# A change to a kernel

A Trainium2 kernel in Tile. Each change is traced through the code before it is run; then its result is given, and at the end why.

## The reference

~~~python
import jax, jax.numpy as jnp
from jax import lax
import numpy as np
D_MODEL = 1024
BATCH = 1
SEQ = 2048
DEPTH = 1
CHUNK = 64
Q_BLOCK = 128
N_HEADS = 8
D_LATENT = D_MODEL // 8
V_HEAD_DIM = 64
ATTN_WIDTH = N_HEADS * V_HEAD_DIM
IDX_HEADS = 8
IDX_DIM = 64
TOPK_MAX = 256
POOL_WINDOWS = (2, 4, 8, 16)
N_POOL_GROUPS = 4
POOL_WIDTH = D_MODEL // 2
POOL_GROUP = POOL_WIDTH // N_POOL_GROUPS
ROPE_THETA = 500000.0
ROPE_FRACTION = 4
D_FF = 11 * D_MODEL // 4
CONV_WIDTH = 3
LN_EPS = 1e-5
ALPHA = (2.0 * DEPTH) ** 0.25
BETA = (8.0 * DEPTH) ** -0.25
PROJ_SIZES = (N_HEADS * D_LATENT,
              D_LATENT,
              IDX_HEADS * IDX_DIM,
              IDX_HEADS,
              IDX_DIM,
              POOL_WIDTH,
              2 * D_MODEL)
PROJ_WIDTH = sum(PROJ_SIZES)
PROJ_SPLITS = tuple(int(v) for v in np.cumsum(PROJ_SIZES)[:-1])
kernel_name = "hybrid_sparse_pool_convffn_deepnorm"
def layer_norm(x, g, b):
    xf = x.astype(jnp.float32)
    mu = jnp.mean(xf, axis=-1, keepdims=True)
    var = jnp.mean(jnp.square(xf - mu), axis=-1, keepdims=True)
    return ((xf - mu) * lax.rsqrt(var + LN_EPS)).astype(x.dtype) * g + b
def rope_cos_sin(positions, dim):
    half = dim // ROPE_FRACTION // 2
    inv_freq = ROPE_THETA ** (-jnp.arange(half, dtype=jnp.float32) / half)
    ang = positions.astype(jnp.float32)[..., None] * inv_freq
    return jnp.cos(ang), jnp.sin(ang)
def apply_partial_rope(x, cos, sin):
    half = cos.shape[-1]
    r = 2 * half
    if x.ndim == 4:
        cos, sin = cos[:, :, None, :], sin[:, :, None, :]
    cos, sin = cos.astype(x.dtype), sin.astype(x.dtype)
    x1, x2 = x[..., :half], x[..., half:r]
    return jnp.concatenate([x1 * cos - x2 * sin, x2 * cos + x1 * sin, x[..., r:]], axis=-1)
def sparse_indexed_attention(q, k_lat, v_lat, q_idx, w_idx, k_idx):
    B, S, H, DL = q.shape
    topk = min(TOPK_MAX, S // 4)
    n_blocks = S // Q_BLOCK
    key_chunk = jnp.arange(S) // CHUNK
    attn_scale = DL ** -0.5
    idx_scale = IDX_DIM ** -0.5
    head_w_scale = IDX_HEADS ** -0.5
    gather = jax.vmap(lambda table, ids: table[ids])
    def one_block(blk):
        start = blk * Q_BLOCK
        qb = lax.dynamic_slice_in_dim(q, start, Q_BLOCK, axis=1)
        qib = lax.dynamic_slice_in_dim(q_idx, start, Q_BLOCK, axis=1)
        wib = lax.dynamic_slice_in_dim(w_idx, start, Q_BLOCK, axis=1)
        q_chunk = (start + jnp.arange(Q_BLOCK)) // CHUNK
        admissible = key_chunk[None, :] <= q_chunk[:, None]
        rel = jax.nn.relu(jnp.einsum('bqhd,bsd->bqhs', qib, k_idx).astype(jnp.float32) * idx_scale)
        idx_score = jnp.einsum('bqh,bqhs->bqs', wib.astype(jnp.float32) * head_w_scale, rel)
        idx_score = jnp.where(admissible[None], idx_score, -jnp.inf)
        _, sel = lax.top_k(idx_score, topk)
        valid = (sel // CHUNK) <= q_chunk[None, :, None]
        k_sel = gather(k_lat, sel)
        v_sel = gather(v_lat, sel)
        s = jnp.einsum('bqhd,bqkd->bqhk', qb, k_sel).astype(jnp.float32) * attn_scale
        s = jnp.where(valid[:, :, None, :], s, -jnp.inf)
        p = jax.nn.softmax(s, axis=-1).astype(v_sel.dtype)
        return jnp.einsum('bqhk,bqkd->bqhd', p, v_sel)
    out = lax.map(one_block, jnp.arange(n_blocks))
    return jnp.transpose(out, (1, 0, 2, 3, 4)).reshape(B, S, H, DL)
def multiscale_pool(u, w_pool, pool_scale):
    B, S, _ = u.shape
    cs = jnp.cumsum(u.astype(jnp.float32), axis=1)
    t = jnp.arange(S)
    means = []
    for g, w in enumerate(POOL_WINDOWS):
        csg = cs[..., g * POOL_GROUP:(g + 1) * POOL_GROUP]
        lagged = jnp.pad(csg, ((0, 0), (w, 0), (0, 0)))[:, :S]
        count = jnp.minimum(t + 1, w).astype(jnp.float32)[None, :, None]
        means.append((csg - lagged) / count)
    pooled = jnp.concatenate(means, axis=-1).astype(u.dtype) - u
    grouped = pooled.reshape(B, S, N_POOL_GROUPS, POOL_GROUP)
    mixed = jnp.einsum('bsgc,gcd->bsgd', grouped, w_pool).reshape(B, S, POOL_WIDTH)
    return mixed * pool_scale
def conv_ffn(x, conv_w, conv_b, w_up, w_down):
    h = x @ w_up
    h = lax.conv_general_dilated(h, conv_w[:, None, :], window_strides=(1,),
                                 padding=[(CONV_WIDTH - 1, 0)],
                                 dimension_numbers=('NWC', 'WIO', 'NWC'),
                                 feature_group_count=2 * D_FF) + conv_b
    gate, val = jnp.split(h, 2, axis=-1)
    return (jax.nn.silu(gate) * val) @ w_down
def setup_inputs(seed: int = 0) -> dict:
    key = jax.random.key(seed)
    ks = jax.random.split(key, 18)
    def nrm(k, shape, scale):
        return jax.random.normal(k, shape, jnp.float32) * scale
    x = nrm(ks[0], (BATCH, SEQ, D_MODEL), 1.0)
    offsets = jax.random.randint(ks[1], (BATCH, 1), 0, 4096, dtype=jnp.int32)
    positions = (offsets + jnp.arange(SEQ, dtype=jnp.int32)[None, :]).astype(jnp.int32)
    return {
        "x": x,
        "positions": positions,
        "w_in": nrm(ks[2], (DEPTH, D_MODEL, PROJ_WIDTH), D_MODEL ** -0.5),
        "w_uv": nrm(ks[3], (DEPTH, N_HEADS, D_LATENT, V_HEAD_DIM), D_LATENT ** -0.5),
        "w_attn_branch": nrm(ks[4], (DEPTH, ATTN_WIDTH, D_MODEL), ATTN_WIDTH ** -0.5),
        "w_pool": nrm(ks[5], (DEPTH, N_POOL_GROUPS, POOL_GROUP, POOL_GROUP), POOL_GROUP ** -0.5),
        "pool_scale": 1.0 + nrm(ks[6], (DEPTH, POOL_WIDTH), 0.1),
        "w_pool_branch": nrm(ks[7], (DEPTH, POOL_WIDTH, D_MODEL), POOL_WIDTH ** -0.5),
        "w_out": nrm(ks[8], (DEPTH, D_MODEL, D_MODEL), BETA * D_MODEL ** -0.5),
        "ln1_g": 1.0 + nrm(ks[9], (DEPTH, D_MODEL), 0.02),
        "ln1_b": nrm(ks[10], (DEPTH, D_MODEL), 0.02),
        "conv_w": nrm(ks[11], (DEPTH, CONV_WIDTH, 2 * D_FF), CONV_WIDTH ** -0.5),
        "conv_b": nrm(ks[12], (DEPTH, 2 * D_FF), 0.01),
        "w_ffn_up": nrm(ks[13], (DEPTH, D_MODEL, 2 * D_FF), D_MODEL ** -0.5),
        "w_ffn_down": nrm(ks[14], (DEPTH, D_FF, D_MODEL), BETA * D_FF ** -0.5),
        "ln2_g": 1.0 + nrm(ks[15], (DEPTH, D_MODEL), 0.02),
        "ln2_b": nrm(ks[16], (DEPTH, D_MODEL), 0.02),
    }
def reference(x, positions, w_in, w_uv, w_attn_branch, w_pool, pool_scale, w_pool_branch,
              w_out, ln1_g, ln1_b, conv_w, conv_b, w_ffn_up, w_ffn_down, ln2_g, ln2_b):
    B, S, _ = x.shape
    cos_q, sin_q = rope_cos_sin(positions, D_LATENT)
    cos_i, sin_i = rope_cos_sin(positions, IDX_DIM)
    for l in range(DEPTH):
        proj = x @ w_in[l]
        q, c_kv, q_idx, w_idx, k_idx, pool_in, gate_logits = jnp.split(proj, PROJ_SPLITS, axis=-1)
        q = apply_partial_rope(q.reshape(B, S, N_HEADS, D_LATENT), cos_q, sin_q)
        k_lat = apply_partial_rope(c_kv, cos_q, sin_q)
        q_idx = apply_partial_rope(q_idx.reshape(B, S, IDX_HEADS, IDX_DIM), cos_i, sin_i)
        k_idx = apply_partial_rope(k_idx, cos_i, sin_i)
        attn = sparse_indexed_attention(q, k_lat, c_kv, q_idx, w_idx, k_idx)
        attn = jnp.einsum('bshd,hde->bshe', attn, w_uv[l]).reshape(B, S, ATTN_WIDTH)
        branch_a = attn @ w_attn_branch[l]
        branch_b = multiscale_pool(pool_in, w_pool[l], pool_scale[l]) @ w_pool_branch[l]
        gate_a, gate_b = jnp.split(jax.nn.sigmoid(gate_logits), 2, axis=-1)
        mixed = (gate_a * branch_a + gate_b * branch_b) @ w_out[l]
        x = layer_norm(ALPHA * x + mixed, ln1_g[l], ln1_b[l])
        ffn = conv_ffn(x, conv_w[l], conv_b[l], w_ffn_up[l], w_ffn_down[l])
        x = layer_norm(ALPHA * x + ffn, ln2_g[l], ln2_b[l])
    return x
_drawn_inputs = setup_inputs
def setup_inputs(seed=0):
    import zlib
    import numpy as np
    out = dict(_drawn_inputs(seed))
    spreads = {}
    factors = {'ln1_g': 2.723, 'ln1_b': 2.801, 'conv_b': 8.0, 'ln2_g': 2.865, 'ln2_b': 2.858}
    for name, (base, spread) in spreads.items():
        noise = np.random.default_rng([zlib.crc32(name.encode()), seed]).standard_normal(out[name].shape)
        drawn = base * np.exp(spread * noise) if base else spread * noise
        out[name] = __import__('jax').numpy.asarray(drawn.astype(out[name].dtype))
    for name, factor in factors.items():
        out[name] = (out[name] * factor).astype(out[name].dtype)
    return out
~~~

## The kernel

This version passes the check below. Parts that the changes do not touch are left out, as marked.

~~~python
import math
from contextlib import ExitStack
import concourse.bass as bass
import concourse.tile as tile
from concourse import mybir
from concourse.masks import make_identity
from concourse._compat import with_exitstack
F32 = mybir.dt.float32
F32R = mybir.dt.float32r
BF16 = mybir.dt.bfloat16
F16 = mybir.dt.float16
I32 = mybir.dt.int32
AF = mybir.ActivationFunctionType
OP = mybir.AluOpType
PSUM = bass.MemoryType.PSUM
S, D = 2048, 1024
P = 128
NB = S // P
G = 512
NG = S // G
RB = G // P
DC = D // P
H, DL, VD = 8, 128, 64
IH, ID = 8, 64
TOPK = 256
PW = 512
WINDOWS = (2, 4, 8, 16)
HALO = 16
DFF = 2816
NF = DFF // P
EPS = 1e-5
ALPHA = 2.0 ** 0.25
C_Q, C_KV, C_IDX, C_POOL, C_GA, C_GB = 0, 1024, 1024, 1736, 2248, 3272
W_IDX = 712
ROT = 16
FREQS = [500000.0 ** (-i / ROT) for i in range(ROT)]
TWO_PI = (6.28125, 0.0019350051879882812, 3.019813448190689e-07, 1.0253376273028358e-11)
MAGIC = 12582912.0
PI32 = 3.1415925
NEG = -3e38
MASKED = -1e30
ULP = 0.6 * 2.0 ** -23
SCALE = DL ** -0.5
SPLIT = (0, 256, 448, 448, 640, 768, 896, 1024)
LAG = 2
LEAD = 2.5
SLACK = 3.0
NPRE = 2
OFF = (4,)
PB = 0
FW = ()
DG = 2
DQ = 0
MS = 'vector'
FIN = 1
GROUPS = ((0, 1), (2,), (3,))
P1AT = (2, 2)
P1N = 1
NFIRST = 1
FINE = "fine"
PAUSE = "pause"
GRAIN = 1
RATE = 0.75
CAP = 1.5
EARLY = 2
SWITCH = "A--"
NSH = (12, 4)
TAIL = ("DPP", "A--", "APV", "D--", "A--", "D--", "A--", "D--")
SCAN = 1.04
def drain(gen):
    for _ in gen:
        pass
class Clocks:
    def __init__(self):
        self.pe = self.dve = self.act = self.pool = 0.0
        self.work = {"dve": 0.0, "act": 0.0, "pool": 0.0}
    def slowest(self):
        return max(self.dve, self.act)
    def backlog(self):
        return self.slowest() - self.pe
class Paced:
    def __init__(self, engine, which, clocks):
        self._e, self._w, self._c = engine, which, clocks
    def __getattr__(self, name):
        f = getattr(self._e, name)
        if not callable(f) or name == "dma_start":
            return f
        def call(*args, **kw):
# ... lines 89 to 112 left out
    def __init__(self, nc, clocks):
        self.tensor = Paced(nc.tensor, "pe", clocks)
        self.vector = Paced(nc.vector, "dve", clocks)
        self.scalar = Paced(nc.scalar, "act", clocks)
        self.gpsimd = Paced(nc.gpsimd, "pool", clocks)
        self.sync = nc.sync
class Share:
    def __init__(self, gen, steps, of):
        self.gen, self.rate, self.credit, self.done = gen, steps / of, 0.0, False
    def tick(self):
        self.credit += self.rate
        while self.credit > 0 and not self.done:
            self.credit -= 1
            self.step()
    def step(self):
        try:
            next(self.gen)
        except StopIteration:
            self.done = True
    def flush(self):
        while not self.done:
            self.step()
class Weights:
    def __init__(self, k, specs, pool=True, first=False):
        self.k, self.specs, self.pool, self.first = k, specs, pool, first
        self.raw, self.parts, self.off = {}, {}, ()
    def load(self, i):
        if i < len(self.specs) and i not in self.raw:
            tiles = []
            for ap in self.specs[i]:
                t = self.k.raw(list(ap.shape))
                self.k.nc.sync.dma_start(t, ap)
                tiles.append(t)
            self.raw[i] = tiles
    def load_one(self, i, n):
        ap = self.specs[i][n]
        t = self.k.raw(list(ap.shape))
        self.k.nc.sync.dma_start(t, ap)
        return t
    def split(self, i, pool=None):
        pool = self.pool and i not in self.off if pool is None else pool
        if i < len(self.specs) and i not in self.parts:
            self.load(i)
            self.parts[i] = [self.k.split_new(t, pool=pool or self.first and (i, n) != (0, 0))
                             for n, t in enumerate(self.raw[i])]
            self.raw[i] = None
    def get(self, i, ahead=2):
        self.split(i)
        for j in range(1, ahead + 1):
            self.load(i + j)
        self.split(i + 1)
        return self.parts.pop(i)
class Kern:
    def __init__(self, ctx, tc, a, out):
# ... lines 167 to 169 left out
        self.const = ctx.enter_context(tc.tile_pool(name="const", bufs=1))
        self.big = ctx.enter_context(tc.tile_pool(name="big", bufs=42))
        self.mid = ctx.enter_context(tc.tile_pool(name="mid", bufs=8))
        self.sm = ctx.enter_context(tc.tile_pool(name="sm", bufs=4))
        self.p1 = ctx.enter_context(tc.tile_pool(name="p1", bufs=4, space=PSUM))
        self.p2 = ctx.enter_context(tc.tile_pool(name="p2", bufs=2, space=PSUM))
        self.dram = ctx.enter_context(tc.tile_pool(name="dram", bufs=1, space=bass.MemoryType.DRAM))
        self.n = 0
        self.credit = self.seen = 0.0
    def _name(self, s):
        self.n += 1
        return f"{s}{self.n}"
    def T(self, shape, dt=F32):
        return self.big.tile(shape, dt, tag="s4", name=self._name("b"))
    def raw(self, shape):
        return self.T(shape)
    def M(self, shape, dt=F32):
        return self.mid.tile(shape, dt, tag="s2", name=self._name("m"))
    def C(self, shape, dt=F32, name="c"):
        n = self._name(name)
        return self.const.tile(shape, dt, tag=n, name=n)
    def sml(self, shape, dt=F32, tag="t", bufs=None):
        return self.sm.tile(shape, dt, tag=tag, name=self._name(tag), bufs=bufs)
    def PS1(self, shape=(P, 512)):
        return self.p1.tile(list(shape), F32, tag="p1", name=self._name("p1_"))
    def PS2(self, shape=(P, 1024)):
        return self.p2.tile(list(shape), F32, tag="p2", name=self._name("p2_"))
    def DT(self, shape, dt=F32, name="d"):
        n = self._name(name)
        return self.dram.tile(shape, dt, tag=n, name=n)
    def split(self, hi, lo, src, pool=False):
        nc = self.nc
        if pool:
            nc.gpsimd.tensor_scalar(hi, src, 1.0, 1.0, op0=OP.mult, op1=OP.mult)
            nc.gpsimd.tensor_tensor(lo, src, hi.bitcast(F32), op=OP.subtract)
        else:
            nc.scalar.activation(hi, src, AF.Copy)
            nc.vector.tensor_tensor(lo, src, hi.bitcast(F32), op=OP.subtract)
    def split_new(self, src, pool=False):
        hi, lo = self.T(list(src.shape), F32R), self.T(list(src.shape), F32R)
        self.split(hi, lo, src, pool)
        return hi, lo
    def mm3(self, ps, ah, al, bh, bl, first, last):
        mm = self.nc.tensor.matmul
        mm(ps, ah, bh, start=first, stop=False)
        mm(ps, ah, bl, start=False, stop=False)
        mm(ps, al, bh, start=False, stop=last)
    def store(self, dst, src):
        self.stores.append((dst, src))
    def after(self, n, f):
        if n == 0:
            f()
        else:
            self.late.append([n, f])
    def flush(self):
        while self.late:
            self.late.pop(0)[1]()
# ... lines 227 to 249 left out
    def run_to_end(self, gen):
        for step in gen:
            self.turn(step)
    def settle(self):
        for _ in range(2):
            for dst, src in self.older:
                self.nc.sync.dma_start(dst, src)
            self.older, self.stores = self.stores, []
    def tables(self):
        nc = self.nc
        posf = self.M([NB, P])
        nc.vector.tensor_copy(posf, self.posi)
        inv = self.C([P, ROT], name="inv")
        for i, f in enumerate(FREQS):
            nc.gpsimd.memset(inv[:, i:i + 1], f)
        pp = self.PS1()
        nc.tensor.transpose(pp[:, :NB], posf, self.ident[:NB, :NB])
        pos = self.C([P, NB], name="pos")
        nc.vector.tensor_copy(pos, pp[:, :NB])
        self.cos = self.C([P, NB, ROT], name="cos")
        self.sin = self.C([P, NB, ROT], name="sin")
        n = NB * ROT
        ang = self.M([P, NB, ROT])
        nc.vector.tensor_tensor(ang, pos.unsqueeze(2).to_broadcast([P, NB, ROT]),
                                inv[:, None, :].to_broadcast([P, NB, ROT]), op=OP.mult)
        ang = ang.rearrange("p b r -> p (b r)")
        kf = self.M([P, n])
        for s in (2.0 ** 21, 2.0 ** 10, 1.0):
            nc.vector.tensor_scalar(kf, ang, 1.0 / (2 * math.pi * s), MAGIC, op0=OP.mult, op1=OP.add)
            nc.vector.tensor_scalar(kf, kf, MAGIC, None, op0=OP.subtract)
            for c in TWO_PI:
                nc.vector.scalar_tensor_tensor(ang, kf, -c * s, ang, op0=OP.mult, op1=OP.add)
        for tab, shift in ((self.sin, 0.0), (self.cos, math.pi / 2)):
            r = self.M([P, n])
            nc.vector.tensor_scalar(r, ang, shift, None, op0=OP.add)
            nc.vector.tensor_scalar(kf, r, PI32, -2 * math.pi, op0=OP.is_gt, op1=OP.mult)
            nc.vector.tensor_tensor(r, r, kf, op=OP.add)
            nc.vector.tensor_scalar(r, r, PI32, -PI32, op0=OP.min, op1=OP.max)
            nc.scalar.activation(tab.rearrange("p b r -> p (b r)"), r, AF.Sin)
        sc = self.M([4, P])
        nc.sync.dma_start(sc, self.a["pool_scale"].rearrange("o (g p) -> (o g) p", p=P))
        nc.tensor.transpose(pp[:, 16:20], sc, self.ident[:4, :4])
        nc.vector.tensor_copy(self.pscale, pp[:, 16:20])
        wp = self.T([P, 4, P])
        nc.sync.dma_start(wp, self.a["w_pool"][0].rearrange("g c d -> c g d"))
        self.wpool = self.C([P, 2, 4, P], F32R, name="wpool")
        self.split(self.wpool[:, 0], self.wpool[:, 1], wp)
    def setup(self):
        nc = self.nc
        self.ident = self.C([P, P], name="ident")
        make_identity(self.tc.nc, self.ident)
        self.mhalf = self.C([P, 1], name="mhalf")
        nc.gpsimd.memset(self.mhalf, -0.5)
        self.ws = self.C([P, NB, IH], name="ws")
        self.kst = self.C([P, S], F32R, name="kst")
        self.halo = self.C([P, 4, HALO], name="halo")
        nc.gpsimd.memset(self.halo, 0.0)
        self.rcount = self.C([P, HALO], name="rcount")
        for t in range(HALO):
            nc.gpsimd.memset(self.rcount[:, t:t + 1], 1.0 / (t + 1))
        self.pscale = self.C([P, 4], name="pscale")
        self.d_cv = [self.DT([G, DL], name="cv") for _ in range(NG)]
        self.d_xT = [[self.DT([P, 2, 2, G], name="xT") for _ in range(DC // 2)] for _ in range(NG)]
        self.d_qi = [self.DT([P, IH * ID], name="qi") for _ in range(NB)]
        self.d_kT = [self.DT([P, G], name="kT") for _ in range(NG)]
        self.d_q = [self.DT([P, H, G], name="q") for _ in range(NG)]
        self.d_gm = [self.DT([P, DC, 2, G], name="gm") for _ in range(NG)]
        self.d_msk = [self.DT([P, P * (b + 1)], BF16, name="msk") for b in range(NB)]
        self.d_at = [self.DT([P, 4, G], name="at") for _ in range(NG)]
        self.d_x1 = [self.DT([P, D], name="x1") for _ in range(NB)]
        self.I = {}
        w = self.a["w_in"][0]
        def cols(c0, n):
            v = w[:, c0:c0 + n].rearrange("(k p) c -> p k c", p=P)
            return [v[:, 0:4], v[:, 4:8]]
        wpb = self.a["w_pool_branch"][0].rearrange("(k p) c -> p k c", p=P)
        specs = []
        self.wi = Weights(self, [cols(C_IDX, 256), cols(C_IDX + 256, 256), cols(C_IDX + 512, 200)], pool=False,
                          first=True)
        for g in range(NG):
            specs += [cols(C_POOL + 256 * c, 256) for c in range(2)]
            specs += [cols(C_Q + 256 * c, 256) for c in range(4)]
            specs += [cols(C_GA + 256 * j, 256) for j in range(4)]
            for j in range(4):
                specs += [cols(C_GB + 256 * j, 256), [wpb[:, :, 256 * j:256 * j + 256]]]
        self.ab = Weights(self, specs)
        self.nab = len(specs) // NG
    def load_x(self, g, parts=1):
        self.xr[g] = [self.T([P, D]) for _ in range(RB)]
        self.load_x_part(g, 0, D // parts)
    def load_x_part(self, g, c0, c1):
        for rb, t in enumerate(self.xr[g]):
            self.nc.sync.dma_start(t[:, c0:c1], self.a["x"][0, (g * RB + rb) * P:(g * RB + rb + 1) * P, c0:c1])
    def transpose_rows(self, rows, out, banks=2):
        for c in range(DC // 2):
            if banks == 1:
                hi, lo = self.T([P, 2, G], F32R), self.T([P, 2, G], F32R)
                for i in range(2):
                    ps = self.PS1()
                    for rb in range(RB):
                        d0 = (2 * c + i) * P
                        self.nc.tensor.transpose(ps[:, rb * P:(rb + 1) * P], rows[rb][:, d0:d0 + P], self.ident)
                    self.split(hi[:, i], lo[:, i], ps)
                out.append((hi, lo))
# ... lines 354 to 356 left out
            for i in range(2):
                for rb in range(RB):
                    d0 = (2 * c + i) * P
                    self.nc.tensor.transpose(ps[:, i, rb * P:(rb + 1) * P], rows[rb][:, d0:d0 + P], self.ident)
            out.append(self.split_new(ps))
            yield 0.9
    def pre_transpose(self, g, pairs):
        out = []
        gen = self.transpose_rows(self.xr.pop(g), out)
        for _ in range(pairs):
            next(gen)
        self.early = (out, gen, pairs)
    def transpose_ahead(self, g, use):
        if self.early is None:
            self.pre_transpose(g, 1)
        (self.xt, gen, n), self.early = self.early, None
        for c in range(DC // 2):
            if c + 1 >= n:
                next(gen, None)
            use(c)
            for i, t in enumerate(self.xt[c]):
                self.store(self.d_xT[g][c][:, i], t.bitcast(F32))
            yield
    def load_parts(self, g, pairs):
        for c in pairs:
            parts = self.T([P, 2, G], F32R), self.T([P, 2, G], F32R)
            for i, t in enumerate(parts):
                self.nc.sync.dma_start(t.bitcast(F32), self.d_xT[g][c][:, i])
            self.xr.setdefault(g, []).append(parts)
    def proj_t(self, ps, w, c0, pairs=range(DC // 2)):
        for dc in (2 * c + i for c in pairs for i in range(2)):
            xh, xl = self.xt[dc // 2]
            wh, wl = w[dc // 4]
            i, j = dc % 2, dc % 4
            self.mm3(ps, wh[:, j, c0:c0 + P], wl[:, j, c0:c0 + P], xh[:, i], xl[:, i], dc == 0, dc == DC - 1)
            if i and dc + 1 < DC and (dc // 2) % GRAIN == GRAIN - 1:
                yield FINE
    def proj_r(self, ps, w, rb, n, pairs=range(DC // 2)):
        r = slice(rb * P, (rb + 1) * P)
        for dc in (2 * c + i for c in pairs for i in range(2)):
            xh, xl = self.xt[dc // 2]
            wh, wl = w[dc // 4]
            i, j = dc % 2, dc % 4
            self.mm3(ps, xh[:, i, r], xl[:, i, r], wh[:, j, :n], wl[:, j, :n], dc == 0, dc == DC - 1)
            if i and dc + 1 < DC and (dc // 2) % GRAIN == GRAIN - 1:
                yield FINE
# ... lines 403 to 421 left out
    def proj_index(self, g, done):
        nc = self.nc
        rows = [self.T([P, 704]) for _ in range(RB)]
        self.rows[g] = rows
        for c in range(3):
            if g == 0:
                self.wi_parts.append(self.wi.get(c))
            w = self.wi_parts[c]
            n = 256 if c < 2 else 200
            if c == 0:
                accs = [self.PS1() for _ in range(RB)]
                def use(pair):
                    for rb in range(RB):
                        drain(self.proj_r(accs[rb][:, :256], w, rb, 256, [pair]))
                yield from self.transpose_ahead(g, use)
                if g + 1 < NG:
                    self.load_x(g + 1)
                else:
                    self.ab.split(0)
                    self.load_parts(0, range(NFIRST))
            for rb in range(RB):
                if c == 0:
                    ps = accs[rb]
                else:
                    if (c, rb) == P1AT and g + 1 < NG:
                        self.pre_transpose(g + 1, P1N)
                    ps = self.PS1()
                    yield from self.proj_r(ps[:, :n], w, rb, n)
                b = g * RB + rb
                if c < 2:
                    nc.scalar.activation(rows[rb][:, c * 256:(c + 1) * 256], ps[:, :256], AF.Copy)
                else:
                    nc.scalar.activation(rows[rb][:, 512:640], ps[:, :128], AF.Copy)
                    nc.scalar.activation(rows[rb][:, 640:704], ps[:, 136:200], AF.Copy)
                    nc.scalar.activation(self.ws[:, b], ps[:, 128:136], AF.Copy, scale=IH ** -0.5)
                yield 2.6
            if c == 0 and g == 0:
                self.tables()
            if c == 1 and done:
                done()
    def finish_index(self, g):
        nc = self.nc
        rows = self.rows.pop(g)
        krs, kds = self.M([P, RB, DL]), self.M([P, RB, 2, ID])
        for rb in range(RB):
            b = g * RB + rb
            r = rows[rb]
            self.store(self.d_cv[g][rb * P:(rb + 1) * P, :], r[:, :DL])
            kr = krs[:, rb]
            self.rope((kr[:, 0:16], kr[:, 16:32]), (r[:, 0:16], r[:, 16:32]),
                      self.cos[:, b], self.sin[:, b], [P, ROT])
            nc.scalar.activation(kr[:, 32:], r[:, 32:DL], AF.Copy)
            v = r[:, 128:704].rearrange("p (h d) -> p h d", d=ID)
            cb = self.cos[:, b, ::2][:, None, :].to_broadcast([P, 9, 8])
            sb = self.sin[:, b, ::2][:, None, :].to_broadcast([P, 9, 8])
            self.rope((v[:, :, 0:8], v[:, :, 8:16]), (v[:, :, 0:8], v[:, :, 8:16]), cb, sb, [P, 9, 8])
            self.store(self.d_qi[b], r[:, 128:640])
            kd = kds[:, rb]
            nc.vector.tensor_copy(kd, r[:, 640:704][:, None, :].to_broadcast([P, 2, ID]))
        def transposes():
            self.keys(g, krs, kds)
        return transposes
    def keys(self, g, krs, kds):
# ... lines 485 to 487 left out
        for rb in range(RB):
            nc.tensor.transpose(pk[:, rb * P:(rb + 1) * P], krs[:, rb], self.ident)
            nc.tensor.transpose(pi[:, rb * P:(rb + 1) * P], kds[:, rb].rearrange("p a d -> p (a d)"), self.ident)
        kT = self.M([P, G])
        nc.scalar.activation(kT, pk, AF.Copy)
# ... lines 493 to 522 left out
    def store_q(self):
        g, c, rows = self.qpend.pop(0)
        for i in range(2):
            ps = self.PS1()
            for rb in range(RB):
                self.nc.tensor.transpose(ps[:, rb * P:(rb + 1) * P], rows[:, rb, i * DL:(i + 1) * DL], self.ident)
            t = self.M([P, G])
            self.nc.scalar.activation(t, ps, AF.Copy)
            self.nc.scalar.dma_start(self.d_q[g][:, 2 * c + i], t)
# ... lines 532 to 560 left out
        def first():
            nc.gpsimd.tensor_copy(self.halo[:, k], u[:, G:])
            add()
        def add():
            cur, s = st["cur"], st["s"]
            nxt = self.T([P, HALO + G])
            lo = HALO - (win - 2 * s)
            nc.gpsimd.tensor_tensor(nxt[:, lo:], cur[:, lo:], cur[:, lo - s:HALO + G - s], op=OP.add)
            st["cur"], st["s"] = nxt, 2 * s
        def last():
            add() if k else first()
            self.fins.append([FIN, less])
        def less():
            cur = st["cur"]
            p = self.M([P, G])
            nc.vector.scalar_tensor_tensor(p, cur[:, HALO:], 1.0 / win, u[:, HALO:], op0=OP.mult, op1=OP.subtract)
            if g == 0:
                t = self.sml([P, HALO], tag="head")
                nc.gpsimd.tensor_tensor(t[:, :win], cur[:, HALO:HALO + win], self.rcount[:, :win], op=OP.mult)
                nc.gpsimd.tensor_tensor(p[:, :win], t[:, :win], u[:, HALO:HALO + win], op=OP.subtract)
            t = self.T([P, 2, G], F32R)
            self.split(t[:, 0], t[:, 1], p)
            self.pooled.append(t)
        return [first] * (k > 0) + [add] * (k - 1) + [last]
    def lazy_step(self):
        for f in self.fins:
            f[0] -= 1
        if self.fins and self.fins[0][0] <= 0:
            self.fins.pop(0)[1]()
        if self.lazy:
            self.lazy.pop(0)()
# ... lines 592 to 604 left out
    def proj_gates(self, g):
# ... lines 606 to 618 left out
                def gate(dst=self.d_gm[g][:, 2 * j + i, 0], ps=ps):
                    ga = self.M([P, G])
                    nc.scalar.activation(ga, ps, AF.Sigmoid)
                    nc.scalar.dma_start(dst, ga)
                self.after(DG, gate)
                yield 5.2
        for j in range(4):
# ... lines 626 to 636 left out
            for i in range(2):
                ps = self.PS1()
                yield from self.proj_t(ps, w, i * P)
                def gate(ps=ps):
                    gb = self.M([P, G])
                    nc.scalar.activation(gb, ps, AF.Sigmoid)
                    gates.append(gb)
                self.after(DG, gate)
                yield 5.2
            if j == 3 and g + 1 < NG:
                self.load_parts(g + 1, range(NPRE, DC // 2))
            if j == 3 and g + 1 == NG:
                self.scores_to(1)
            (wh, wl), = self.ab.get(base + 5 + 2 * j)
            for i in range(2):
# ... lines 652 to 659 left out
                nc.vector.tensor_tensor(gates[i], ps, gates[i], op=OP.mult)
                self.store(self.d_gm[g][:, 2 * j + i, 1], gates[i])
                if j == 3 and g + 1 == NG:
                    self.scores_to(2 * i + 2)
                yield 2.6
    def index_scores(self, g):
# ... lines 666 to 668 left out
        def load(b):
            rows[b] = self.M([P, IH * ID])
            nc.sync.dma_start(rows[b], self.d_qi[b])
        def double(b):
            qd = doubled[b] = self.T([P, IH, 2, ID])
            nc.vector.tensor_copy(qd, rows.pop(b).rearrange("p (h d) -> p h d", d=ID)[:, :, None, :]
                                  .to_broadcast([P, IH, 2, ID]))
        def prepare(b):
            qd = doubled.pop(b)
            ps = self.PS2([P, IH, P])
            for h in range(IH):
                nc.tensor.transpose(ps[:, h], qd[:, h].rearrange("p a d -> p (a d)"), self.ident)
            parts[b] = self.split_new(ps)
        load(blocks[0])
        yield PAUSE
        double(blocks[0])
        yield PAUSE
        prepare(blocks[0])
        yield PAUSE
        for b in blocks:
            N = P * (b + 1)
            more = b + 1 in blocks
            if more:
                load(b + 1)
            qh, ql = parts.pop(b)
            if N <= 1024:
                spans = [(0, N)]
            else:
                spans = [(0, N - SPLIT[b // 2]), (N - SPLIT[b // 2], N)]
            tiles = [self.T([P, hi - lo]) for lo, hi in spans]
            self.I[b] = tiles
            for h in range(IH):
                if h == 3 and more:
                    double(b + 1)
                if h == 5 and more:
                    prepare(b + 1)
                wsc = self.ws[:, b, h:h + 1]
                for t, (lo, hi) in enumerate(spans):
                    nch = 1 if hi - lo <= 512 else 2
                    cw = (hi - lo) // nch
                    ps = self.PS2([P, 2, 512])
                    for c in range(nch):
                        ks = slice(lo + c * cw, lo + c * cw + cw)
                        nc.tensor.matmul(ps[:, c, :cw], qh[:, h], self.kst[:, ks], start=True, stop=False)
                        nc.tensor.matmul(ps[:, c, :cw], ql[:, h], self.kst[:, ks], start=False, stop=True)
                    rl = self.T([P, nch, cw])
                    nc.scalar.activation(rl, ps[:, :nch, :cw], AF.Relu, scale=ID ** -0.5)
# ... lines 716 to 723 left out
    def select(self, halves):
# ... lines 725 to 731 left out
        F = []
# ... lines 733 to 777 left out
        for _ in pend:
            pass
        for k, half in enumerate(halves):
# ... lines 781 to 801 left out
            for i, b in enumerate(half):
                N = P * (b + 1)
# ... lines 804 to 837 left out
    def attn_setup(self):
        v0, k0, v1, k1, w = self.vkw
        (a, b), (c, d) = self.split_new(k0), self.split_new(v0)
        self.uvh, self.uvl = self.split_new(w, pool=True)
        (e, f), (g, h) = self.split_new(k1, pool=True), self.split_new(v1, pool=True)
        self.kh, self.kl, self.vh, self.vl = [a, e], [b, f], [c, g], [d, h]
# ... lines 844 to 859 left out
    def split_q(self, b):
        q, m = self.qraw.pop(b)
        self.qs[b] = self.split_new(q, pool=b > 0) + (m,)
    def scores(self, b, hf):
# ... lines 864 to 874 left out
        N = P * (b + 1)
# ... lines 876 to 909 left out
    def values(self, b, hf):
        nc = self.nc
        st = self.unit.pop((b, hf))
        acc = []
        def av(kb, pt):
# ... lines 915 to 918 left out
            if kb == b:
                i = b % 2
                if i == 0:
                    self.pair[hf] = (self.T([P, 4, 2, P], F32R), self.T([P, 4, 2, P], F32R), [])
                oh, ol, rs = self.pair[hf]
                rs.append(st["r"])
                o = self.T([P, 4, P])
                nc.scalar.activation(o.rearrange("p h q -> p (h q)"), acc[0], AF.Copy)
                self.split(oh[:, :, i], ol[:, :, i], o, pool=PB <= b < NB - 1)
                if i == 1:
                    r = self.M([P, 2, 4, VD])
                    for n, v in enumerate(rs):
                        nc.gpsimd.tensor_copy(r[:, n], v.unsqueeze(2).to_broadcast([P, 4, VD]))
                    self.tails.append([2, lambda: tail(oh, ol, r)])
        def tail(oh, ol, r):
            u, v = self.PS1([P, 2, 2, P]), self.PS1([P, 2, 2, P])
            for j in range(2):
                for i in range(2):
                    nc.tensor.transpose(v[:, j, i], r[:, i, 2 * j:2 * j + 2].rearrange("p h e -> p (h e)"), self.ident)
            rs = self.M([P, 2, 2, P])
            nc.scalar.activation(rs, v, AF.Copy)
            for j in range(2):
                for i in range(2):
                    h4 = 2 * j + i
                    h = hf * 4 + h4
                    self.mm3(u[:, j], self.uvh[:, h], self.uvl[:, h], oh[:, h4], ol[:, h4], i == 0, i == 1)
            at = self.M([P, 2, 2, P])
            nc.vector.tensor_tensor(at, u, rs, op=OP.mult)
            g, rb = divmod(b - 1, RB)
            self.store(self.d_at[g][:, 2 * hf:2 * hf + 2, rb * P:(rb + 2) * P], at.rearrange("p j i q -> p j (i q)"))
        for kb in range(b + 1):
            ps = self.PS1([P, 4, P])
            for h4 in range(4):
                p = st["p"][h4][kb // 8]
                nc.tensor.transpose(ps[:, h4], p[:, (kb % 8) * P:(kb % 8 + 1) * P], self.ident)
            pt = self.T([P, 2, 512], F32R)
            self.split(pt[:, 0], pt[:, 1], ps.rearrange("p h q -> p (h q)"))
            self.avq.append(lambda kb=kb, pt=pt: av(kb, pt))
            self.advance(LAG)
            yield 1.1
    def advance(self, lag):
        for t in self.tails:
            t[0] -= 1
        while self.tails and self.tails[0][0] <= 0:
            self.tails.pop(0)[1]()
        while len(self.avq) > lag:
            self.avq.pop(0)()
    def attention_start(self):
        units = [(b, hf) for b in range(NB) for hf in range(2)]
        self.units = units
        self.ends = [0]
        for b, _ in units:
            self.ends.append(self.ends[-1] + b + 1)
        self.spos, self.sdone = 0.0, False
        def chain():
            for b, hf in units:
                for part in self.scores(b, hf):
                    yield part * (b + 1)
        self.schain = chain()
    def ahead(self, tpos):
        t = tpos + LEAD
        u = 0
        while u < len(self.units) and self.ends[u + 1] <= t:
            u += 1
        if u + 1 >= len(self.units):
            target = self.ends[-1] + 1
        else:
            part = (t - self.ends[u]) / (self.ends[u + 1] - self.ends[u])
            target = self.ends[u + 1] + part * (self.ends[u + 2] - self.ends[u + 1])
        self.scores_to(target)
    def scores_to(self, target):
        while not self.sdone and self.spos < target - 1e-6:
            step = next(self.schain, None)
            if step is None:
                self.sdone = True
            else:
                self.spos += step
    def attention(self):
        tpos = 0
        for u, (b, hf) in enumerate(self.units):
            self.ahead(tpos)
            self.scores_to(self.ends[u + 1])
            if u + 1 == len(self.units):
                self.wab = [self.mix_load("w_attn_branch", k, True) for k in range(4)]
            for _ in self.values(b, hf):
                tpos += 1
                self.ahead(tpos)
                yield
        for _ in range(3):
            self.advance(0)
    def load_norm(self, g, b):
        t = []
        for n in (g, b):
            v = self.T([P, D])
            self.nc.sync.dma_start(v, self.a[n].partition_broadcast(P).rearrange("p o d -> p (o d)"))
            t.append(v)
        return t
    def moments(self, y):
        nc = self.nc
        st = self.sml([P, 2, nc.vector.BN_STATS_DIM], tag="bn")
        for i in range(2):
            nc.vector.bn_stats(st[:, i], y[:, i * 512:(i + 1) * 512])
        mv = self.sml([P, nc.vector.BN_AGGR_DIM], tag="mv")
        nc.vector.bn_aggr(mv, st)
        return mv
    def layer_norm(self, y, gb):
        nc = self.nc
        mv = self.moments(y)
        v, r, t = (self.sml([P, 1], tag=x) for x in ("lv", "lr", "lt"))
        nc.gpsimd.tensor_scalar(v, mv[:, 1:2], EPS, None, op0=OP.add)
        self.rsqrt(r, t, v)
        nc.vector.scalar_tensor_tensor(y, y, mv[:, 0:1], gb[0], op0=OP.subtract, op1=OP.mult)
        nc.vector.scalar_tensor_tensor(y, y, r, gb[1], op0=OP.mult, op1=OP.add)
    def rsqrt(self, r, t, v):
        nc = self.nc
        nc.gpsimd.tensor_tensor(r, v, self.mhalf, op=OP.pow)
        nc.gpsimd.tensor_tensor(t, r, r, op=OP.mult)
        nc.gpsimd.tensor_tensor(t, t, v, op=OP.mult)
        nc.gpsimd.tensor_scalar(t, t, -0.5, 1.5, op0=OP.mult, op1=OP.add)
        nc.gpsimd.tensor_tensor(r, r, t, op=OP.mult)
    def mix_load(self, w, k, pool):
        t = self.T([P, D])
        self.nc.sync.dma_start(t, self.a[w][0, k * P:(k + 1) * P, :])
        return self.split_new(t, pool=pool)
    def mix_out(self):
        nc = self.nc
        def load_at(g):
            t = [self.T([P, 2, G]) for _ in range(2)]
            for i in range(2):
                nc.sync.dma_start(t[i], self.d_at[g][:, 2 * i:2 * i + 2])
            return t
        gms = []
        def load_gm(n):
            if n < NG * DC:
                gm = self.T([P, 2, G])
                nc.sync.dma_start(gm, self.d_gm[n // DC][:, n % DC])
                gms.append(gm)
# ... lines 1056 to 1135 left out
    def x1_rows(self, hf, q, rbs=range(RB)):
        t = []
        for rb in rbs:
            r = self.T([P, D])
            self.nc.sync.dma_start(r, self.d_x1[hf * 8 + q * RB + rb])
            t.append(r)
        return t
# ... lines 1143 to 1176 left out
    def ffn(self):
# ... lines 1178 to 1197 left out
        def hidden(ab, hh, hlow, lo=0, hi=1024, engine=nc.gpsimd):
            c = slice(lo, hi)
            engine.tensor_tensor(ab[0][:, c], ab[0][:, c], ab[1][:, c], op=OP.mult)
            nc.scalar.activation(hh[:, c], ab[0][:, c], AF.Copy)
            engine.tensor_tensor(hlow[:, c], ab[0][:, c], hh[:, c].bitcast(F32), op=OP.subtract)
        def project(ps, w, q):
            wh, wl = w
            for dc in range(DC):
                xh, xl = xts[q][dc // 2]
                self.mm3(ps[:, q], wh[:, dc], wl[:, dc], xh[:, dc % 2], xl[:, dc % 2], dc == 0, dc == DC - 1)
# ... lines 1208 to 1224 left out
        def norm_tick():
            for gen in list(norming):
                if next(gen, "end") == "end":
                    norming.remove(gen)
        def norm(acc, hf, gb, rb):
            where = {"P": nc.gpsimd, "V": nc.vector, "-": None}
            act, gain, shift = (where.get(x, x == "A") for x in (TAIL[rb] if hf else SWITCH))
            b = hf * 8 + rb
            norming.append(self.norm_stages(acc[rb], gb, act, gain, shift, self.out[0, b * P:(b + 1) * P, :]))
            norm_tick()
        def load_acc(acc, hf):
            t = self.T([P, D])
            nc.sync.dma_start(t, self.d_x1[hf * 8 + len(acc)])
            acc.append(t)
        def norms(acc):
            gb = self.load_norm("ln2_g", "ln2_b")
            for rb in range(8):
                norm(acc, 0, gb, rb)
                yield
            while norming:
                norm_tick()
                yield
        old, acc = None, []
        for hf in range(2):
            pend = []
            for f in range(NF):
# ... lines 1251 to 1302 left out
                if f == NF - 1 and hf == 0:
                    ahead = []
                    def transposed():
                        for r in (rows, None):
                            ahead.append([])
                            yield from self.transpose_rows(r or self.x1_rows(1, 1), ahead[-1])
                    tr = Share(transposed(), 8, 8)
                    tr.step()
                    tr.step()
                    for n, _ in enumerate(down(pend, acc)):
                        if n < 3 or n > 4:
                            tr.step()
                        yield
# ... lines 1316 to 1318 left out
                elif f == NF - 1:
                    gb = self.load_norm("ln2_g", "ln2_b")
                    for _ in down(pend, acc, done=lambda rb: norm(acc, 1, gb, rb)):
                        yield
                    while norming:
                        norm_tick()
                elif f and (hf == 0 or f > 2) and (hf == 0 or f < NF - 2):
                    drain(down(pend[:-1], acc, hf == 0 and f == 1))
                    pend = pend[-1:]
                yield
    def scores_and_selection(self, groups):
        for g in groups:
            yield from self.index_scores(g)
        blocks = [b for g in groups for b in range(g * RB, (g + 1) * RB) if b >= 2]
        h = len(blocks) // 2 if len(blocks) < 4 else 2
        yield from self.select([blocks[:h], blocks[h:]])
    def run(self):
        self.qpend, self.rows, self.wi_parts, self.keyed, self.selected = [], {}, [], -1, 1
        self.early, self.xr = None, {}
        self.qraw, self.qs, self.unit, self.avq, self.tails = {}, {}, {}, [], []
        self.pair = {}
        self.load_x(0, 2)
        self.posi = self.M([NB, P], I32)
        self.nc.sync.dma_start(self.posi, self.a["positions"].rearrange("o (b p) -> (o b) p", p=P))
        self.setup()
        self.wi.raw[0] = [self.wi.load_one(0, 0)]
        self.load_x_part(0, D // 2, D)
        self.wi.raw[0].append(self.wi.load_one(0, 1))
        self.pre_transpose(0, 2)
        self.wi.split(0)
        for groups in GROUPS:
            self.bg.append((lambda g=groups[-1]: self.keyed >= g, self.scores_and_selection(groups)))
        done = None
        for g in range(NG):
            self.run_to_end(self.proj_index(g, done))
            done = self.finish_index(g)
        self.load_parts(0, range(NFIRST, DC // 2))
        for g in range(NG):
            for i, step in enumerate(self.proj_pool(g)):
                if i == 1 and g == 0:
                    done()
                    self.wi_parts = None
                self.turn(step)
            self.run_to_end(self.proj_q(g))
            self.run_to_end(self.proj_gates(g))
# ... lines 1364 to 1370 left out
def hybrid_block(ctx, tc, a, out):
    Kern(ctx, tc, a, out).run()
_INS = ["x", "positions", "w_in", "w_uv", "w_attn_branch", "w_pool", "pool_scale", "w_pool_branch", "w_out",
        "ln1_g", "ln1_b", "conv_w", "conv_b", "w_ffn_up", "w_ffn_down", "ln2_g", "ln2_b"]
def kernel(**inputs):
    import numpy as np
    import concourse.bacc as bacc
    from concourse.bass_utils import run_bass_kernel_spmd
    nc = bacc.Bacc("TRN2", target_bir_lowering=False, num_devices=1)
    arrays, a = {}, {}
    for name in _INS:
        v = np.ascontiguousarray(inputs[name])
        arrays[f"in_{name}_dram"] = v
        a[name] = nc.dram_tensor(f"in_{name}_dram", v.shape, mybir.dt.from_np(v.dtype), kind="ExternalInput").ap()
    out = nc.dram_tensor("out_0_dram", (1, S, D), F32, kind="ExternalOutput").ap()
# ... lines 1386 to 1390 left out
~~~

## The check

Each version is built for the chip and then run in the instruction-level simulator with its race detector on. The run must end, and the outputs must be finite and agree with the reference within bounds. A version can fail by a data race, a semaphore race, a deadlock, NaN or inf, wrong values, a read of memory that it has not written, or a refusal by the build. The simulator fills memory that was never written with NaN and refuses most reads of bytes that still belong to an earlier tile. Tile gives a tile its slot at its first write; tiles of one tag take their slots in the order in which the code first writes them, while other ready work may be reordered; a deadlock over slots is found when the kernel is built. The race detector takes semaphore waits and drains, with what follows from them, as order. Queue order serves between TensorE's matmuls and transposes, except in the row-tile case below; on another engine it does not order a compute instruction's write after an earlier compute instruction's read, whatever the distance. It also counts as data races, when nothing orders them, two engines on one PSUM bank and 32-partition quadrant, reads included; two matmuls from different row tiles of one tiling mode into one bank and quadrant; and two Pool instructions in which different Q7 cores both read or both write the same 16 partitions, the cores being counted from each operand's start partition. A wait on an engine's compute instruction covers its earlier compute instructions. Most reads of SBUF or PSUM bytes last written under another tensor's name are refused, padding included.

## Change 1, to the kernel above

~~~diff
--- before.py
+++ after.py
@@ -42,10 +42,16 @@
 ULP = 0.6 * 2.0 ** -23
 SCALE = DL ** -0.5
 SPLIT = (0, 256, 448, 448, 640, 768, 896, 1024)
-LAG = 2
+LAG = 3
 LEAD = 2.5
 SLACK = 3.0
 NPRE = 2
+PN = (1, 1, 1)
+PG = (0,)
+HD, HP = 3, 5
+XAT = 0
+SPC, SPN, SPG = 0, 1, 0
+TLAG = 3
 OFF = (4,)
 PB = 0
 FW = ()
@@ -65,7 +71,7 @@
 EARLY = 2
 SWITCH = "A--"
 NSH = (12, 4)
-TAIL = ("DPP", "A--", "APV", "D--", "A--", "D--", "A--", "D--")
+TAIL = ("DPP", "A--", "APV", "D--", "A--", "A--", "A--", "A--")
 SCAN = 1.04
 def drain(gen):
     for _ in gen:
@@ -286,9 +292,7 @@
             nc.vector.tensor_tensor(r, r, kf, op=OP.add)
             nc.vector.tensor_scalar(r, r, PI32, -PI32, op0=OP.min, op1=OP.max)
             nc.scalar.activation(tab.rearrange("p b r -> p (b r)"), r, AF.Sin)
-        sc = self.M([4, P])
-        nc.sync.dma_start(sc, self.a["pool_scale"].rearrange("o (g p) -> (o g) p", p=P))
-        nc.tensor.transpose(pp[:, 16:20], sc, self.ident[:4, :4])
+        nc.tensor.transpose(pp[:, 16:20], self.psc, self.ident[:4, :4])
         nc.vector.tensor_copy(self.pscale, pp[:, 16:20])
         wp = self.T([P, 4, P])
         nc.sync.dma_start(wp, self.a["w_pool"][0].rearrange("g c d -> c g d"))
@@ -375,7 +379,7 @@
                 next(gen, None)
             use(c)
             for i, t in enumerate(self.xt[c]):
-                self.store(self.d_xT[g][c][:, i], t.bitcast(F32))
+                self.spill.append((self.d_xT[g][c][:, i], t.bitcast(F32)))
             yield
     def load_parts(self, g, pairs):
         for c in pairs:
@@ -433,10 +437,13 @@
                 def use(pair):
                     for rb in range(RB):
                         drain(self.proj_r(accs[rb][:, :256], w, rb, 256, [pair]))
-                yield from self.transpose_ahead(g, use)
-                if g + 1 < NG:
-                    self.load_x(g + 1)
-                else:
+                n = 0
+                for _ in self.transpose_ahead(g, use):
+                    if n == (XAT if g else 3) and g + 1 < NG:
+                        self.load_x(g + 1)
+                    n += 1
+                    yield
+                if g + 1 == NG:
                     self.ab.split(0)
                     self.load_parts(0, range(NFIRST))
             for rb in range(RB):
@@ -454,6 +461,10 @@
                     nc.scalar.activation(rows[rb][:, 512:640], ps[:, :128], AF.Copy)
                     nc.scalar.activation(rows[rb][:, 640:704], ps[:, 136:200], AF.Copy)
                     nc.scalar.activation(self.ws[:, b], ps[:, 128:136], AF.Copy, scale=IH ** -0.5)
+                if c >= SPC and (g or c >= SPG):
+                    for _ in range(SPN):
+                        if self.spill:
+                            self.store(*self.spill.pop(0))
                 yield 2.6
             if c == 0 and g == 0:
                 self.tables()
@@ -680,11 +691,14 @@
                 nc.tensor.transpose(ps[:, h], qd[:, h].rearrange("p a d -> p (a d)"), self.ident)
             parts[b] = self.split_new(ps)
         load(blocks[0])
-        yield PAUSE
+        for _ in range(PN[0] if g in PG else 1):
+            yield PAUSE
         double(blocks[0])
-        yield PAUSE
+        for _ in range(PN[1] if g in PG else 1):
+            yield PAUSE
         prepare(blocks[0])
-        yield PAUSE
+        for _ in range(PN[2] if g in PG else 1):
+            yield PAUSE
         for b in blocks:
             N = P * (b + 1)
             more = b + 1 in blocks
@@ -698,9 +712,9 @@
             tiles = [self.T([P, hi - lo]) for lo, hi in spans]
             self.I[b] = tiles
             for h in range(IH):
-                if h == 3 and more:
+                if h == HD and more:
                     double(b + 1)
-                if h == 5 and more:
+                if h == HP and more:
                     prepare(b + 1)
                 wsc = self.ws[:, b, h:h + 1]
                 for t, (lo, hi) in enumerate(spans):
@@ -929,7 +943,7 @@
                     r = self.M([P, 2, 4, VD])
                     for n, v in enumerate(rs):
                         nc.gpsimd.tensor_copy(r[:, n], v.unsqueeze(2).to_broadcast([P, 4, VD]))
-                    self.tails.append([2, lambda: tail(oh, ol, r)])
+                    self.tails.append([TLAG, lambda: tail(oh, ol, r)])
         def tail(oh, ol, r):
             u, v = self.PS1([P, 2, 2, P]), self.PS1([P, 2, 2, P])
             for j in range(2):
@@ -1336,10 +1350,12 @@
         self.qpend, self.rows, self.wi_parts, self.keyed, self.selected = [], {}, [], -1, 1
         self.early, self.xr = None, {}
         self.qraw, self.qs, self.unit, self.avq, self.tails = {}, {}, {}, [], []
-        self.pair = {}
+        self.pair, self.spill = {}, []
         self.load_x(0, 2)
         self.posi = self.M([NB, P], I32)
         self.nc.sync.dma_start(self.posi, self.a["positions"].rearrange("o (b p) -> (o b) p", p=P))
+        self.psc = self.M([4, P])
+        self.nc.sync.dma_start(self.psc, self.a["pool_scale"].rearrange("o (g p) -> (o g) p", p=P))
         self.setup()
         self.wi.raw[0] = [self.wi.load_one(0, 0)]
         self.load_x_part(0, D // 2, D)
@@ -1351,6 +1367,8 @@
         done = None
         for g in range(NG):
             self.run_to_end(self.proj_index(g, done))
+            while self.spill:
+                self.store(*self.spill.pop(0))
             done = self.finish_index(g)
         self.load_parts(0, range(NFIRST, DC // 2))
         for g in range(NG):
~~~

### Trace

1. The hunks, in order.
- LAG 2 to 3: one more `pt` tile (tag s4) waits in `avq`. New constants PN, PG, HD, HP, XAT, SPC, SPN, SPG, TLAG.
- TAIL: rows 5 and 7 of the second half go from "D--" to "A--".
- `tables`: `sc` is replaced by `self.psc`.
- `transpose_ahead`: the `d_xT` stores go to the list `self.spill`.
- `proj_index`: `load_x(g + 1)` moves inside the transpose loop; one spilled store is issued after each row block.
- `index_scores`: PAUSE counts and the constants HD, HP.
- `values`: tail delay 2 to 3; the tail takes two p1 tiles.
- `run`: `self.spill`, an early DMA into `self.psc` (tag s2, 8 slots), a spill flush after each `proj_index`.

2. `index_scores`. PN is all ones, so every loop yields one PAUSE. HD, HP = 3, 5 equal the old literals. The traced code is unchanged.

3. TAIL. `where.get(x, x == "A")` gives act=True, gain=None, shift=None for "A--". Rows 1, 4 and 6 run that combination, as does SWITCH. `norm_stages` is left out, so its operands cannot be examined.

4. `self.psc`. Who writes it before `transpose(pp[:, 16:20], self.psc, ...)`? The DMA in `run`, under the same tile name, all 4 x 128 elements. Does holding an s2 slot from the start overfill the tag? Up to the end of `tables` the printed M tiles are posi, psc, posf, ang, kf, r, r: 7 of 8, the same count as with `sc`. `setup` and the printed first part of `proj_index` take none. The transpose reads fp32 SBUF and writes PSUM, as before.

5. Spill counting. Each group appends 4 pairs x 2 = 8 entries. The condition `c >= 0 and (g or c >= 0)` always holds, so one entry is popped per row block. c=0 pops pair 0 (hi, lo) and pair 1 (hi, lo); c=1 pops pairs 2 and 3; c=2 finds the list empty. All 8 are handed to `store` within the group. Are they traced before their readers? The first reader is `load_parts(0, range(NFIRST))` at g=3, which reads `d_xT[0][0]`, queued three groups earlier. Group 3's last entry is queued at c=1, rb=3, and is read only during `proj_gates(2)`. `turn`, which issues queued stores, is left out; `finish_index` queues later stores through the same path. The `xt` tiles stay live through c=2 for `proj_r` in any case, and the spilled APs refer to the tiles themselves, so rebinding `self.xt` does not disturb them.

6. Moved `load_x`. For g=0 it fires at n=3, the last yield, with nothing traced between it and the old position. For g=1, 2 it fires at n=0. Does it collide with `self.xr`? `self.xr.pop(g)` ran in `pre_transpose` at (c, rb) = (2, 2) of the previous group, and the new key is g+1. The reader `pre_transpose(g + 1, 1)` comes later in the same group. With P1N=1: pair 0 is pre-transposed; c=0 has `c + 1 >= n`, so pair 1 is transposed before the yield at n=0. Pairs 2 and 3 still need the four rows of x[g]. The inner `n` is reassigned, but for c=0 the block uses `accs` and `ps[:, :256]`; `n = 256 if c < 2 else 200` is reset at c=1.

7. s4 pressure from step 6, 42 slots. At n=0 of g=1: `wi_parts` 3 x 2 x 2 = 12; x[g] 4; x[g+1] 4; pairs 0 and 1 of `xt` 4; the previous group's `rows` 4 until roped and stored. That is 28. With pairs 2, 3 it is 32; x[g] is freed when pair 3 is transposed. This group's `rows` get slots at first write, after the loop. The old code at that later point held 12 + 8 + 4 + 4 + 4 = 32; the new peak is also 32, reached earlier. Background score tiles come on top: group (0, 1) starts once `keyed >= 1`, in g=2 after c=1, past the g=2 transposes; in g=3 no `load_x` is issued. The extra time for which the earlier load holds its slots therefore never meets the background work.

8. LAG = 3. `av(kb, pt)` runs three steps after its `pt` is queued, in queue order. Four `pt` tiles are live instead of three. The head of `av` is left out, so the pool of `acc` is not printed. If it is p1 (4 slots): the new unit's `acc` is written at its av(0), after the old unit's `acc` was copied out by `activation(o, acc[0])` in the preceding av. A tail adds u and v. The step's `ps` is released by `split`, which is traced before `advance`. Every release then depends only on earlier-traced work, apart from `acc`: acc + u + v = 3 of 4. `u` is read by `tensor_tensor(at, u, rs)` inside the same tail.

9. Can `self.pair[hf]` be overwritten early? It is set inside `av` in queue order, and the tail closure binds oh, ol, r as locals of that `av` call. Units (0,0), (0,1), (1,0), (1,1): steps 1, 2, 3-4, 5-6. The avs run in that same order at steps 4 to 9, so the even block fills index 0 before the odd block fills index 1. The `st["p"]` tiles are read in the step loop, not in the delayed part.

10. TLAG = 3 at the end of attention. Is the last tail ever run? After the last step of unit (15,1), `avq` holds kb = 13, 14, 15. `for _ in range(3): self.advance(0)` follows.
- Call 1: decrements existing tails (none; the tail of (15,0) fired early in the 16 steps of this unit), then drains `avq`; av(15) has `kb == b`, `i == 1`, and appends `[3, tail]`.
- Call 2: the counter goes to 2.
- Call 3: the counter goes to 1; `self.tails[0][0] <= 0` is false.
With the old value 2 the counter reached 0 on call 3, which explains `range(3)`. Now the tail for blocks 14, 15, hf=1 is never traced within `attention`. `advance` is called in the printed code only from `values` and this loop; `flush` handles `self.late`, and `settle` handles stores.

11. Consequence. `divmod(14, 4)` gives g=3, rb=2, so `d_at[3][:, 2:4, 256:512]` is never written. `load_at(3)` reads `d_at[3][:, 2 * i:2 * i + 2]`; for i=1 this covers the full 512 columns, half of them unwritten. The end of `run` and most of `mix_out` are left out; no printed line drains `self.tails`. The tiles oh, ol, r, which the missing tail would have read, have only accessors that are traced before it, so they are released and cause no slot cycle.

12. Weighing. Steps 2 to 9 close or only raise slot use slightly; a slot deadlock is possible but not shown. Step 10 is certain on every schedule. The first event is the DMA read of DRAM bytes that nothing wrote. The check lists a read of unwritten memory as its own failure; if that DMA were let through, the NaN fill would reach rows 1792 to 2047 of the output through the attention branch. The forecast is a failure on the unwritten read in `load_at(3)`, with NaN as the second candidate.

Verdict before the run: it reads memory that it has not written, or goes out of bounds (chance of passing: 4 in 100).

### Result

The version produced NaN or inf.

~~~text
NonfiniteError: at81_183 has 65536 nan elements, 50%
~~~

## Trying a fix

Step 10 found this fault. The message's 65536 nan elements equal 128 x 2 x 256, the columns that step 11 names, and 50% of the 128 x 2 x 512 read. Closing the drain needs `TLAG + 1` calls of `advance(0)`: one queues the tail, three count it down. Keeping `TLAG` preserves the longer delay.

~~~diff
--- before.py
+++ after.py
@@ -1019,5 +1019,5 @@
                 self.ahead(tpos)
                 yield
-        for _ in range(3):
+        for _ in range(TLAG + 1):
             self.advance(0)
     def load_norm(self, g, b):
~~~

The first call empties `avq` and queues the last tail with count 3; calls two to four bring it to 0, so its `store` fills `d_at[3][:, 2:4, 256:512]`. The store is still queued inside `attention`, as before the change. The last tail takes two p1 tiles after all `acc` and `ps` tiles have their readers traced. The remaining risk is a slot cycle that the newly traced tail brings, or a race in left-out lines that the NaN hid; it looks small. Chance of passing: 88 in 100.

The patched version passed the check.

The run confirms that four calls of `advance(0)` trace the last tail, and that the feared slot cycle or race does not show; it was not run on a chip. The patch cures the fault. It gives up no part of the change and ties the drain to `TLAG`. No other printed drain depends on the constant. The other hunks, passing together, are not proven one by one.

## Why change 1 failed

The deciding rule comes from the code: `advance` first decrements the tails and fires those at 0, and only then drains `avq`, so a tail queued by a call is not counted down in that call. Before the change the start value 2 protected these lines: three calls were just enough.

A chip would be harmed too (not run): heads 4 to 7 of rows 1792 to 2047 would be read from DRAM that this kernel never wrote.

The trace in hindsight. The forecast of a failure and its cause were right, but the kind was wrong: step 12 and the verdict named a read of unwritten memory, and the run failed on NaN, which step 12 had ranked second. Step 10 decided it, and step 11 named the unwritten region exactly. One loose detail, harmless: step 6 says "nothing traced between it and the old position"; one `yield`, hence one `turn`, lies between, though in g=0 that `turn` traces nothing. Steps 3, 5, 7, 8 and 11 rested on left-out lines (`norm_stages`, `turn`, `keys`, the head of `av`, the end of `run`). The runs settle them for the simulator: nothing left out drains `self.tails` in time, and the patched version, which differs only in the final loop, passes, so the possible slot deadlock does not occur. The trace named no second fault.

To carry over. When a countdown delay for deferred work is raised, run the final drain loop by hand: count its calls against the new start value, noting whether the decrement comes before or after the last item is queued.
